# A change to a kernel

A Trainium2 kernel in raw Bass. Each change is traced through the code before it is run; then its result is given, and at the end why.

## The inputs

From the reference program:

~~~python
D_MODEL = 1024
BATCH = 1
SEQ = 256
DEPTH = 4
N_MIXERS = 3
N_FOX_LAYERS = (DEPTH + 2) // 3
N_HGRN_LAYERS = (DEPTH + 1) // 3
N_CONV_LAYERS = DEPTH // 3
FOX_HEADS = 16
FOX_HEAD_DIM = D_MODEL // FOX_HEADS
FOX_BLOCK = 128
FOX_IN_WIDTH = 3 * D_MODEL + FOX_HEADS
FORGET_BIAS_INIT = 1.0
HGRN_EXPAND = 128
HGRN_HEADS = D_MODEL // HGRN_EXPAND
HGRN_KEY_DIM = HGRN_EXPAND
HGRN_VAL_DIM = D_MODEL // HGRN_HEADS
HGRN_KEY_WIDTH = HGRN_HEADS * HGRN_KEY_DIM
HGRN_VAL_WIDTH = HGRN_HEADS * HGRN_VAL_DIM
HGRN_IN_WIDTH = 2 * HGRN_KEY_WIDTH + 2 * HGRN_VAL_WIDTH
HGRN_CHUNK = 64
CONV_WIDTH = 3
N_GROUPS = 4
EXPERTS_PER_GROUP = 8
N_EXPERTS = N_GROUPS * EXPERTS_PER_GROUP
TOP_K = 2
EXPERT_DIM = 256
DEEPNORM_ALPHA = (2 * DEPTH) ** 0.25
DEEPNORM_BETA = (8 * DEPTH) ** -0.25
LN_EPS = 1e-5
RMS_EPS = 1e-6
kernel_name = 'hybrid_fox_hgrn2_shortconv_hmoe_deepnorm'
_drawn_inputs = setup_inputs
def setup_inputs(seed: int = 0) -> dict:
    key = jax.random.key(seed)
    ks = jax.random.split(key, 22)
    d = D_MODEL
    return {
        'x': _normal(ks[0], (BATCH, SEQ, d), 1.0),
        'ln_mix_g': 1.0 + _normal(ks[1], (DEPTH, d), 0.02),
        'ln_mix_b': _normal(ks[2], (DEPTH, d), 0.02),
        'ln_ffn_g': 1.0 + _normal(ks[3], (DEPTH, d), 0.02),
        'ln_ffn_b': _normal(ks[4], (DEPTH, d), 0.02),
        'fox_w_in': _normal(ks[5], (N_FOX_LAYERS, d, FOX_IN_WIDTH), d ** -0.5),
        'fox_b_f': FORGET_BIAS_INIT + _normal(ks[6], (N_FOX_LAYERS, FOX_HEADS), 0.1),
        'fox_w_out': _normal(ks[7], (N_FOX_LAYERS, d, d), d ** -0.5 * DEEPNORM_BETA),
        'hgrn_w_in': _normal(ks[8], (N_HGRN_LAYERS, d, HGRN_IN_WIDTH), d ** -0.5),
        'hgrn_lb_logits': _normal(ks[9], (DEPTH, HGRN_KEY_WIDTH), 0.1),
        'hgrn_norm_g': 1.0 + _normal(ks[10], (N_HGRN_LAYERS, HGRN_VAL_DIM), 0.02),
        'hgrn_w_out': _normal(ks[11], (N_HGRN_LAYERS, HGRN_VAL_WIDTH, d), HGRN_VAL_WIDTH ** -0.5 * DEEPNORM_BETA),
        'conv_w_in': _normal(ks[12], (N_CONV_LAYERS, d, 3 * d), d ** -0.5),
        'conv_w': _normal(ks[13], (N_CONV_LAYERS, CONV_WIDTH, d), CONV_WIDTH ** -0.5),
        'conv_w_out': _normal(ks[14], (N_CONV_LAYERS, d, d), d ** -0.5 * DEEPNORM_BETA),
        'moe_w_group': _normal(ks[15], (DEPTH, d, N_GROUPS), d ** -0.5),
        'moe_b_group': _normal(ks[16], (DEPTH, N_GROUPS), 0.01),
        'moe_w_expert': _normal(ks[17], (DEPTH, d, N_EXPERTS), d ** -0.5),
        'moe_b_expert': _normal(ks[18], (DEPTH, N_EXPERTS), 0.01),
        'moe_w_gate': _normal(ks[19], (DEPTH, N_EXPERTS, d, EXPERT_DIM), d ** -0.5),
        'moe_w_up': _normal(ks[20], (DEPTH, N_EXPERTS, d, EXPERT_DIM), d ** -0.5),
        'moe_w_down': _normal(ks[21], (DEPTH, N_EXPERTS, EXPERT_DIM, d), EXPERT_DIM ** -0.5 * DEEPNORM_BETA),
    }
def setup_inputs(seed=0):
    import zlib
    import numpy as np
    out = dict(_drawn_inputs(seed))
    spreads = {}
    factors = {'fox_b_f': 3.877,
     'hgrn_lb_logits': 6.402,
     'hgrn_norm_g': 7.12,
     'moe_b_group': 8.0,
     'moe_b_expert': 8.0}
    for name, (base, spread) in spreads.items():
        noise = np.random.default_rng([zlib.crc32(name.encode()), seed]).standard_normal(out[name].shape)
        drawn = base * np.exp(spread * noise) if base else spread * noise
        out[name] = __import__('jax').numpy.asarray(drawn.astype(out[name].dtype))
    for name, factor in factors.items():
        out[name] = (out[name] * factor).astype(out[name].dtype)
    return out
~~~

## The kernel

This version passes the check below. Parts that the changes do not touch are left out, as marked.

~~~python
import math
from contextlib import ExitStack
import numpy as np
import concourse.bass as bass
from concourse import mybir
F32 = mybir.dt.float32
I32 = mybir.dt.int32
ACT = mybir.ActivationFunctionType
ALU = mybir.AluOpType
AX = mybir.AxisListType.X
P = 128
D = 1024
KD = D // P
T = 256
TC = T // P
DEPTH = 4
HEADS, HD = 16, 64
HH, HK = 8, 128
CW = 3
NG, EG = 4, 8
NE = NG * EG
ED = 256
FC = ED // P
HB = 512
NH = D // HB
# ... lines 26 to 28 left out
QE = 4
W = P // QE
NQ = NE // QE
NW = T // W
GU = 4
QU = GU + FC
# ... lines 35 to 40 stand in the diff
KINDS = [layer % 3 for layer in range(DEPTH)]
# ... lines 42 to 48 stand in the diff
def constants():
    i, j = np.arange(P)[:, None], np.arange(P)[None, :]
    parts = {
# ... lines 52 to 68 left out
    at, n = {}, 0
    for name, a in parts.items():
        at[name] = (n, n + a.shape[1])
# ... lines 72 to 77 stand in the diff
        self.of = {"A": 0, "V": 0}
        self.user, self.before = {}, {}
    def add(self, key, bank, drainer):
        self.no[key] = len(self.no) + 1
        self.bank[key], self.drainer[key] = bank, drainer
        self.of[drainer] += 1
        self.count[key] = self.of[drainer]
        self.before[key] = self.user.get(bank)
        self.user[bank] = key
    def mark(self, name, banks):
        self.before[name] = [self.user[b] for b in banks if b in self.user]
def plan():
    f = Fills()
    turn = [0]
    def rot(n, base=0):
        turn[0] += 1
        return base + turn[0] % n
    def transposed_x(j):
        for c in range(TC):
            for half in range(2):
                f.add(("xT", j, c, half), rot(4), "V" if (c, half) == (1, 1) else "A")
    transposed_x(-1)
# ... lines 100 to 120 stand in the diff
                f.add(("omlb", l, h), rot(8), "A")
            for h in range(NH):
                for c in range(TC):
# ... lines 124 to 161 left out
FILLS = plan()
def build(nc, a, out):
    with ExitStack() as ctx:
        def sb(name, shape, dt=F32):
            return ctx.enter_context(nc.sbuf_tensor(name, shape, dt))
        def sem(name):
            return ctx.enter_context(nc.semaphore(name))
        ring = sb("ring", [P, RING, UNIT])
        x = sb("x", [P, TC, D])
# ... lines 171 to 178 stand in the diff
        taps = sb("taps", [P, CW, KD])
        most = sb("most", [P, DEPTH], I32)
        psum = ctx.enter_context(nc.psum_tensor("psum", [P, 8, HB], F32))
        def table(name):
            return const[:, CONST_AT[name][0]:CONST_AT[name][1]]
        ident, ones, tri, strict = (table(n) for n in ("ident", "ones", "tri", "strict"))
# ... lines 185 to 187 left out
        def region(t, at, shape):
            n = int(np.prod(shape))
            v = t[:, at:at + n]
            if len(shape) == 1:
                return v
            names = "abcd"[:len(shape)]
            spec = f"p ({' '.join(names)}) -> p {' '.join(names)}"
            return v.rearrange(spec, **{k: s for k, s in zip(names[:-1], shape[:-1])})
# ... lines 196 to 220 stand in the diff
        scT = region(extra, 5120, [2, 3, P])
        square = region(extra, 5888, [TC, P])
        norm_g = region(small, 384, [HK])
        ssq = region(small, 336, [TC, HH])
# ... lines 225 to 234 stand in the diff
        silu_g = region(work, 3072, [ED])
        h_sb = region(work, 3328, [ED])
        hT = region(work, 3584, [FC + TC, P])
# ... lines 238 to 261 left out
        cmax = region(small, 236, [1])
        lb_in_sb = region(small, 240, [DEPTH, KD])
        lb_e = region(small, 272, [DEPTH, KD])
# ... lines 265 to 279 stand in the diff
        drained_by = {"A": sem("drained_act"), "V": sem("drained_dve")}
        x_ready, z_ready = sem("x_ready"), sem("z_ready")
        var_ready, seed_ready = sem("var_ready"), sem("seed_ready")
        ones_set = sem("ones_set")
        dve_step, act_step = sem("dve_step"), sem("act_step")
        lfz_ready, lfe_ready, lf_ready = sem("lfz_ready"), sem("lfe_ready"), sem("lf_ready")
        nmax_ready, p_ready = sem("nmax_ready"), sem("p_ready")
        fg_ready, log_ready = sem("fg_ready"), sem("log_ready")
        lbx_ready, lbe_ready, diag_ready = sem("lbx_ready"), sem("lbe_ready"), sem("diag_ready")
# ... lines 289 to 291 left out
        pad_set, y_conv = sem("pad_set"), sem("y_conv")
        dge_ready, ege_ready, picked_ready, most_ready = (sem(n) for n in ("dge_ready", "ege_ready", "picked_ready", "most_ready"))
        MOE = ("sel_ready", "gathered", "xw_ready", "silu_ready", "h_ready", "hT_filled", "hT_ready",
               "y_filled", "y0_ready", "y1_ready", "sel_made")
        first = {n: sem(f"{n}_1") for n in MOE}
        more = {n: sem(f"{n}_n") for n in MOE + ("combined", "shifted")}
        first["unit_used"], more["unit_used"] = unit_used, sem("unit_used_n")
        more_in = [sem(f"more_in{s}") for s in range(RING)]
# ... lines 300 to 302 left out
        def filled(key):
            return bank_filled, FILLS.no[key]
        def drained(key):
            return drained_by[FILLS.drainer[key]], FILLS.count[key]
        def bank(key, n=HB, at=0):
            return psum[:, FILLS.bank[key], at:at + n]
        def landed(n):
# ... lines 310 to 319 stand in the diff
                        return (out_half0, l + 1) if m == IN_UNITS[kind] else (z_ready, TC * (2 * l + 1))
                    name = {0: "qqkkvv", 1: "ffqqiigg", 2: "bbcchh"}[kind][m]
                    if name in "vig" or (kind == 1 and name == "f"):
# ... lines 323 to 332 left out
        def _(sp):
            w_in = {0: a["fox_w_in"], 1: a["hgrn_w_in"], 2: a["conv_w_in"]}
            w_out = {0: a["fox_w_out"], 1: a["hgrn_w_out"], 2: a["conv_w_out"]}
            def mixer(l):
                kind, j = KINDS[l], KINDS[:l].count(KINDS[l])
                for m in range(MIX_UNITS[kind]):
                    n = MIX_BASE[l] + m
                    if m < IN_UNITS[kind]:
                        col = (HGRN_ORDER[m] if kind == 1 else m) * HB
                        src = w_in[kind][j].rearrange("(p k) c -> p k c", k=KD)[:, :, col:col + HB]
                    else:
                        col = (m - IN_UNITS[kind]) * HB
                        src = w_out[kind][j].rearrange("(k p) c -> p k c", p=P)[:, :, col:col + HB]
                    dst = slot(n).rearrange("p (k c) -> p k c", k=KD)
                    if n >= RING:
                        sp.wait_ge(*used(n - RING))
# ... lines 349 to 384 stand in the diff
                experts(l)
                runs = more_path(sp, l, runs, experts_more)
                sp.wait_ge(more["unit_used"], runs * (MORE * QU) + FREE)
            for c in range(TC):
                sp.wait_ge(x_ready, TC * (2 * DEPTH - 1) + c + 1)
                sp.dma_start(out[0, c * P:(c + 1) * P, :], x[:, c, :]).then_inc(out_written, 16)
# ... lines 391 to 403 stand in the diff
                    pool.wait_ge(x_ready, TC * j)
                for g, name in enumerate(names):
                    pool.dma_start(affine[:, g, :], a[name][l].partition_broadcast(P)).then_inc(affine_in, 16)
# ... lines 407 to 417 stand in the diff
                pool.dma_start(w_router[:, :, 0:NG], a["moe_w_group"][l].rearrange("(p k) c -> p k c", k=KD)).then_inc(w_r_in, 16)
# ... lines 419 to 424 stand in the diff
                    pool.dma_start(qa[65:66, :, :], cum[0:HEADS, 0:1, :]).then_inc(cum_in, 16)
                    pool.dma_start(ka[64:65, :, :], cum[0:HEADS, 1:2, :]).then_inc(cum_in, 16)
                elif kind == 1:
                    for h in range(HH):
                        pool.wait_ge(*drained(("E", l, h, TC - 1, 1)))
# ... lines 430 to 439 left out
        def _(pe):
# ... lines 441 to 465 left out
            def weights_unit(l, n, name, m0):
                pe.wait_ge(*landed(n))
                w = slot(n).rearrange("p (k c) -> p k c", k=KD)
                for m in range(2):
                    key = (name, l, m0 + m)
                    free(key)
                    for s in range(2):
                        at = (2 * m + s) * P
                        for k in range(KD):
                            last = nc.tensor.matmul(bank(key, T, s * T), w[:, k, at:at + P], xT[:, k, :],
                                                    start=(k == 0), stop=(k == KD - 1))
                    last.then_inc(bank_filled, 1)
# ... lines 478 to 492 left out
            def output_projection(l, lhs):
                for h in range(NH):
# ... lines 495 to 497 left out
                    for c in range(TC):
                        for k in range(KD):
                            last = nc.tensor.matmul(psum[:, 4 + NH * c + h, :], lhs[:, k, c * P:(c + 1) * P], w[:, k, :],
# ... lines 501 to 503 left out
                    if h == 0:
                        last.then_inc(out_half0, 1)
            def o_transposes(l, ready):
                for c in range(TC):
                    pe.wait_ge(*ready(c))
                    for half in range(2):
                        transposes(("oT", l, c, half),
# ... lines 511 to 516 stand in the diff
                for c in range(TC):
                    for k in range(KD):
                        last = nc.tensor.matmul(bank(key, HEADS, c * HEADS), xT[:, k, c * P:(c + 1) * P], wf[:, k, :],
# ... lines 520 to 531 stand in the diff
                                 start=False, stop=True).then_inc(bank_filled, 1)
                for m in range(2):
                    tokens_unit(l, base + 4 + m, "v", m)
                pe.wait_ge(*drained(("q", l, 3)))
# ... lines 536 to 558 stand in the diff
                        pair = slice((g // 2) * P, (g // 2 + 1) * P)
                        nc.tensor.matmul(bank(key, P), pT[:, g % 2, 0:P], v_sb[:, 0, pair], start=True, stop=True)
                        nc.tensor.matmul(bank(key, P, P), pT[:, g % 2, P:T], v_sb[:, 0, pair], start=True, stop=False)
                        nc.tensor.matmul(bank(key, P, P), pT[:, g % 2, T:3 * P], v_sb[:, 1, pair],
                                         start=False, stop=True).then_inc(bank_filled, 1)
                o_transposes(l, lambda c: drained(("O", l, HEADS - 1)))
# ... lines 565 to 652 left out
            def gather(sems, n, par, half):
                pe.wait_ge(sems["sel_ready"], n + 1)
                pe.wait_ge(sems["xw_ready"], n * 2 + (half + FREE))
                for i in range(4):
                    for c in range(TC):
                        xk = x[:, c, :].rearrange("p (m k) -> p k m", k=KD)[:, 4 * half + i, :]
# ... lines 659 to 671 stand in the diff
                            rows = slice(W * e, W * (e + 1))
                            last = nc.tensor.matmul(psum[rows, 0, :].rearrange("p (t f) -> p t f", t=2),
                                                    xw[:, par, k, rows], w[:, e, kk],
                                                    start=(k == 0), stop=(k == KD - 1))
                    last.then_inc(sems["unit_used"], 1)
                if ahead:
                    gather(sems, n + 1, 1 - par, 0)
# ... lines 679 to 682 left out
                for c in range(TC):
                    last = nc.tensor.transpose(psum[:, 3, (FC + c) * P:(FC + c + 1) * P], selg[:, par, c, :], ident)
                last.then_inc(sems["hT_filled"], 1)
                if ahead:
                    gather(sems, n + 1, 1 - par, 1)
# ... lines 688 to 696 stand in the diff
                            last = nc.tensor.matmul(psum[rows, 2 + h, :], hT[:, j, rows], w[:, e, h * HB:(h + 1) * HB],
                                                    start=(j == 0), stop=(j == FC - 1))
                        if h == 0 and j == FC - 1:
                            last.then_inc(sems["y_filled"], 1)
                    last.then_inc(sems["unit_used"], 1)
                pe.wait_ge(sems["y0_ready"], n + (1 + FREE))
                pe.wait_ge(sems["y1_ready"], n + (1 + FREE))
                for c in range(TC):
                    for h in range(NH):
                        last = nc.tensor.matmul(psum[:, 4 + NH * c + h, :], hT[:, FC + c, :], y_sb[:, h * HB:(h + 1) * HB],
                                                start=False, stop=last_quad, skip_group_check=True)
                    if last_quad and sems is first:
                        last.then_inc(z_ready, 1)
# ... lines 710 to 734 stand in the diff
                wait_xT(2 * l - 1)
                if KINDS[l] == 0:
                    attention(l, KINDS[:l].count(0))
# ... lines 738 to 759 left out
                nc.tensor.matmul(bank(key, NE, 2 * NE), ones, picked[:, 1, :], start=False, stop=True).then_inc(bank_filled, 1)
                free(("moe banks", l))
                experts(l)
                runs = more_path(pe, l, runs, experts_more)
                if l < DEPTH - 1:
# ... lines 765 to 772 stand in the diff
                ins.then_inc(act_step, 1)
                act.wait_ge(act_step, steps[0])
            def drain(key, dst, src, func=ACT.Copy, **kw):
                act.wait_ge(*filled(key))
                nc.scalar.activation(dst, src, func, **kw).then_inc(drained_by["A"], 1)
# ... lines 778 to 795 left out
            def attention(l, j):
# ... lines 797 to 799 left out
                nc.scalar.activation(lf_t, lf_t, ACT.Ln, bias=1.0).then_inc(lfe_ready, 1)
                for m in range(4):
                    key = ("q", l, m)
                    act.wait_ge(*filled(key))
                    for s in range(2):
                        ins = nc.scalar.activation(qa[0:HD, 4 * m + s:4 * m + s + 3:2, :],
# ... lines 806 to 824 stand in the diff
                    for s, name in enumerate(("lb", "omlb")):
                        drain((name, l, h), lbs[:, s, h * HB:(h + 1) * HB], bank((name, l, h)))
                for h in range(NH):
                    for c in range(TC):
                        drain(("fg", l, h, c), fg[:, c, h * HB:(h + 1) * HB], bank(("fg", l, h, c)), ACT.Sigmoid)
                for m in range(4):
                    drain(("q", l, m), qT[:, 2 * m:2 * m + 2, :], bank(("q", l, m)).rearrange("p (m t) -> p m t", m=2))
# ... lines 832 to 842 left out
                for h in range(HH + 2):
# ... lines 844 to 851 left out
                    if h >= 2:
                        g = h - 2
                        act.wait_ge(*filled(("pv", l, g)))
                        act.wait_ge(ssq_ready, g)
                        for c in range(TC):
                            ins = nc.scalar.activation(square[:, c, :], bank(("pv", l, g), P, c * P), ACT.Square,
                                                       accum_out=ssq[:, c, g:g + 1])
                        ins.then_inc(ssq_ready, 1)
# ... lines 860 to 866 stand in the diff
                act.wait_ge(sems["gathered"], n * 2 + half + 1)
                nc.scalar.activation(xw[:, par, 4 * half:4 * half + 4, :], psum[:, 1, :].rearrange("p (k s) -> p k s", k=4),
                                     ACT.Copy).then_inc(sems["xw_ready"], 1)
            def quad(sems, n, par, ahead):
                act.wait_ge(sems["unit_used"], n * QU + (GU + spare(sems)))
                nc.scalar.activation(silu_g, psum[:, 0, 0:ED], ACT.Silu).then_inc(sems["silu_ready"], 1)
                if ahead:
                    tokens(sems, n + 1, 1 - par, 0)
                    tokens(sems, n + 1, 1 - par, 1)
                act.wait_ge(sems["unit_used"], n * QU + (QU + spare(sems)))
                nc.scalar.activation(y_sb[:, HB:D], psum[:, 3, :], ACT.Copy).then_inc(sems["y1_ready"], 1)
# ... lines 878 to 885 left out
            def experts_more(l, runs):
                with act.Fori(0, NW - 1) as w:
                    with act.Fori(0, NQ) as q:
                        n = runs * MORE + w * NQ + q
                        tokens(more, n, 0, 0)
                        tokens(more, n, 0, 1)
                        quad(more, n, 0, False)
# ... lines 893 to 901 stand in the diff
                    attention(l, KINDS[:l].count(0))
                elif KINDS[l] == 1:
# ... lines 904 to 916 left out
        def _(dve):
# ... lines 918 to 928 left out
                v.tensor_copy(xT[:, 4:8, P:T], bank(key).rearrange("p (k t) -> p k t", k=4)).then_inc(drained_by["V"], 1)
# ... lines 930 to 957 left out
            def attention(l, j):
# ... lines 959 to 968 left out
                for m in range(4):
                    key = ("k", l, m)
                    dve.wait_ge(*filled(key))
                    for s in range(2):
                        ins = v.tensor_copy(ka[0:HD, 4 * m + s:4 * m + s + 3:2, :],
                                            psum[HD * s:HD * (s + 1), FILLS.bank[key], :].rearrange("p (m t) -> p m t", m=2))
                    ins.then_inc(drained_by["V"], 1)
                key = ("cum", l)
                dve.wait_ge(*filled(key))
# ... lines 978 to 996 stand in the diff
                        dve.wait_ge(*filled(key))
                        for c in range(TC):
                            ins = v.tensor_scalar(o_sb[:, c, g * HD:(g + 1) * HD], bank(key, HD, c * P + (g % 2) * HD),
                                                  rsum[:, g % 2, c:c + 1], None, ALU.mult)
                        ins.then_inc(drained_by["V"], 1)
                o_drains(l)
            def lower_bounds():
                l = KINDS.index(1)
                dve.wait_ge(lb_in, 16)
                step(v.tensor_reduce(lb_m, lb_in_sb.rearrange("p r k -> p k r"), AX, ALU.max))
                v.tensor_tensor(lb_e, lb_in_sb, lb_m.unsqueeze(1).to_broadcast([P, DEPTH, KD]),
                                ALU.subtract).then_inc(lbx_ready, 1)
                dve.wait_ge(lbe_ready, 1)
                step(v.tensor_reduce(lb_s, lb_e.rearrange("p r k -> p k r"), AX, ALU.add))
                step(v.reciprocal(lb_s, lb_s))
                step(v.tensor_reduce(lb_m, lb_e[:, 1:l + 1, :].rearrange("p r k -> p k r"), AX, ALU.add))
                step(v.tensor_tensor(lb_v[:, 0, :], lb_m, lb_s, ALU.mult))
                step(v.tensor_scalar(lb_v[:, 1, :], lb_v[:, 0, :], -1.0, 1.0, ALU.mult, ALU.add))
# ... lines 1015 to 1071 left out
            def convolution(l):
                dve.wait_ge(taps_in, 16 * CW)
                dve.wait_ge(pad_set, 1)
                for m in range(4):
                    key = ("h", l, m)
# ... lines 1077 to 1083 stand in the diff
                        for k in (2 * m, 2 * m + 1):
                            z, tap = zT[:, k, w:w + T], taps[:, w, k:k + 1]
                            if w == 0:
                                ins = v.tensor_scalar(yT[:, k, :], z, tap, None, ALU.mult)
                            else:
                                ins = v.scalar_tensor_tensor(out=yT[:, k, :], in0=z, scalar=tap, in1=yT[:, k, :],
# ... lines 1090 to 1150 left out
            def quad(sems, n, ahead):
                if ahead:
                    ahead()
                dve.wait_ge(sems["silu_ready"], n + 1)
                v.tensor_tensor(h_sb, silu_g, psum[:, 0, ED:2 * ED], ALU.mult).then_inc(sems["h_ready"], 1)
                dve.wait_ge(sems["hT_filled"], n + (1 + FREE))
                v.tensor_copy(hT, psum[:, 3, :].rearrange("p (i s) -> p i s", i=FC + TC)).then_inc(sems["hT_ready"], 1)
                dve.wait_ge(sems["y_filled"], n + 1)
                v.tensor_copy(y_sb[:, 0:HB], psum[:, 2, :]).then_inc(sems["y0_ready"], 1)
# ... lines 1160 to 1169 left out
            def experts_more(l, runs):
                dve.wait_ge(z_ready, TC * (2 * l + 2))
                with dve.Fori(0, NW - 1) as w:
                    v.tensor_scalar(rank, rank, float(-W), None, ALU.add).then_inc(more["shifted"], 1)
                    with dve.Fori(0, NQ) as q:
                        n = runs * MORE + w * NQ + q
                        dve.wait_ge(more["shifted"], runs * (NW - 1) + w + 1)
                        dve.wait_ge(more["combined"], n + FREE)
                        select(more, n, q * QE, 0)
                        quad(more, n, None)
# ... lines 1180 to 1186 stand in the diff
                if KINDS[l] == 0:
                    attention(l, KINDS[:l].count(0))
                elif KINDS[l] == 1:
# ... lines 1190 to 1215 left out
~~~

## The check

Each version is built for the chip and then run in the instruction-level simulator with its race detector on. The run must end, and the outputs must be finite and agree with the reference within bounds. A version can fail by a data race, a semaphore race, a deadlock, NaN or inf, wrong values, a read of memory that it has not written, or a refusal by the build. The simulator fills memory that was never written with NaN and refuses most reads of bytes that still belong to an earlier tile.

## Change 1, to the kernel above

~~~diff
--- before.py
+++ after.py
@@ -35,6 +35,7 @@
 UNIT = 4096
 RING = 6
 assert QU % RING == 0
+EARLY = 3
 WINDOW_LIMIT = W
 MORE = (NW - 1) * NQ
 FREE = 1
@@ -42,7 +43,7 @@
 IN_UNITS = {0: 6, 1: 8, 2: 6}
 HGRN_ORDER = [2, 3, 0, 1, 4, 5, 6, 7]
 MIX_UNITS = {k: n + NH for k, n in IN_UNITS.items()}
-MIX_BASE = [sum(MIX_UNITS[k] for k in KINDS[:l]) + NQ * QU * l for l in range(DEPTH)]
+MIX_BASE = [sum(MIX_UNITS[k] for k in KINDS[:l]) + (NQ * QU - EARLY) * l for l in range(DEPTH)]
 MOE_BASE = [MIX_BASE[l] + MIX_UNITS[KINDS[l]] for l in range(DEPTH)]
 LEVELS = [64, 32, 16, 8, 4, 2, 1]
 NL = len(LEVELS) + 1
@@ -72,6 +73,8 @@
         n += a.shape[1]
     return np.concatenate([np.asarray(a, np.float32) for a in parts.values()], 1), at
 CONST, CONST_AT = constants()
+EARLY_AT = 6160
+O_AT = EARLY_AT + UNIT
 class Fills:
     def __init__(self):
         self.no, self.bank, self.drainer, self.count = {}, {}, {}, {}
@@ -100,21 +103,22 @@
     for l in range(DEPTH):
         kind = KINDS[l]
         if kind == 0:
-            f.add(("f", l), rot(8), "V")
             for name, drainer in (("q", "A"), ("k", "V")):
                 for m in range(4):
                     f.add((name, l, m), rot(8), drainer)
+                if name == "q":
+                    f.add(("f", l), rot(8), "V")
             f.add(("cum", l), rot(8), "V")
             for h in range(NH):
                 for c in range(TC):
                     f.add(("v", l, h, c), rot(8), "A")
-            for h in range(HEADS + 2):
+            for h in range(HEADS + 3):
                 if h < HEADS:
                     f.add(("S", l, h), rot(8), "V")
-                if 1 <= h <= HEADS:
-                    f.add(("PT", l, h - 1), rot(8), "A")
-                if h >= 2:
-                    f.add(("O", l, h - 2), rot(8), "V")
+                if 2 <= h < HEADS + 2:
+                    f.add(("PT", l, h - 2), rot(8), "A")
+                if h >= 3:
+                    f.add(("O", l, h - 3), rot(8), "V")
         elif kind == 1:
             for h in range(NH):
                 f.add(("lb", l, h), rot(8), "A")
@@ -171,8 +175,8 @@
         xT = sb("xT", [P, KD, T])
         affine = sb("affine", [P, 2, D])
         const = sb("const", [P, CONST.shape[1]])
-        work = sb("work", [P, 12288])
-        extra = sb("extra", [P, 6144])
+        work = sb("work", [P, EARLY_AT + EARLY * UNIT])
+        extra = work[:, O_AT + TC * D:]
         small = sb("small", [P, 512])
         w_router = sb("w_router", [P, KD, NG + NE])
         b_router = sb("b_router", [P, DEPTH, NG + NE])
@@ -196,25 +200,24 @@
         qa = region(work, 0, [HEADS, T])
         ka = region(work, 4096, [HEADS, T])
         v_sb = region(work, 8192, [TC, D])
-        o_sb = region(work, 10240, [TC, D])
-        sm = region(extra, 0, [2, 384])
-        pexp = region(extra, 768, [2, 384])
-        pT = region(extra, 1536, [2, 384])
-        cum = region(extra, 2304, [2, T])
-        lf = region(extra, 2816, [TC, HEADS])
-        lf_t = region(extra, 2848, [TC, HEADS])
-        lf_z = region(extra, 2880, [TC, HEADS])
-        wf = region(extra, 3072, [KD, HEADS])
-        bf = region(extra, 3200, [HEADS])
-        nmax = region(extra, 2944, [2, TC])
-        psums = region(extra, 3216, [HEADS, TC])
-        rsum = region(extra, 2952, [2, TC])
+        o_sb = region(work, O_AT, [TC, D])
+        cum = region(work, O_AT, [2, T])
+        lf = region(work, O_AT + 512, [TC, HEADS])
+        lf_t = region(work, O_AT + 544, [TC, HEADS])
+        lf_z = region(work, O_AT + 576, [TC, HEADS])
+        wf = region(work, 5504, [KD, HEADS])
+        bf = region(work, 5632, [HEADS])
+        sm = region(extra, 0, [3, 384])
+        pT = region(extra, 1152, [2, 384])
+        psums = region(extra, 1920, [HEADS, TC])
+        nmax = region(extra, 1952, [3, TC])
+        rsum = region(extra, 1958, [2, TC])
         qT = region(work, 0, [HH, T])
         kT = region(work, 2048, [HH, T])
         fg = region(work, 4096, [TC, D])
         i_sb = region(work, 6144, [TC, D])
         sg_sb = region(work, 8192, [TC, D])
-        lbs = region(work, 10240, [2, D])
+        lbs = region(work, O_AT, [2, D])
         lb_diag = region(work, 6144, [2, KD, P])
         qk = region(extra, 0, [2, TC, NL, P])
         masked = region(extra, 4096, [NL, P])
@@ -225,10 +228,9 @@
         ssq_t = region(small, 352, [TC, HH])
         rms = region(small, 368, [TC, HH])
         bT = region(work, 0, [KD, T])
-        cT = region(work, 2048, [KD, T])
-        yT = region(work, 4096, [KD, T])
         PADT = T + CW - 1
-        zT = region(work, 6144, [KD, PADT])
+        zT = region(work, 2048, [KD, PADT])
+        yT = region(work, 2048 + KD * PADT, [KD, T])
         xw = region(work, 0, [2, KD, P])
         sel = region(work, 2048, [2, TC, P])
         selg = region(work, 2560, [2, TC, P])
@@ -265,15 +267,16 @@
         lb_m = region(small, 304, [KD])
         lb_s = region(small, 312, [KD])
         lb_v = region(small, 320, [2, KD])
-        picked = region(extra, 0, [TC, NE])
-        gates = region(extra, 64, [TC, NE])
-        rank = region(extra, 128, [TC, NE])
-        a1 = region(extra, 192, [TC, NE])
-        a2 = region(extra, 256, [TC, NE])
-        le = region(extra, 320, [TC, NE])
+        picked = region(work, 5120, [TC, NE])
+        gates = region(work, 5184, [TC, NE])
+        rank = region(work, 5248, [TC, NE])
+        a1 = region(work, 5312, [TC, NE])
+        a2 = region(work, 5376, [TC, NE])
+        le = region(work, 5440, [TC, NE])
         const_in, x_in, b_in, w_r_in, wf_in, taps_in, lb_in, cum_in, norm_in = (
             sem(n) for n in ("const_in", "x_in", "b_in", "w_r_in", "wf_in", "taps_in", "lb_in", "cum_in", "norm_in"))
-        affine_in = sem("affine_in")
+        affine_in, tables_in = sem("affine_in"), sem("tables_in")
+        early_in = [sem(f"early_in{s}") for s in range(EARLY)]
         unit_in = [sem(f"unit_in{s}") for s in range(RING)]
         unit_used, out_half0 = sem("unit_used"), sem("out_half0")
         bank_filled = sem("bank_filled")
@@ -310,10 +313,12 @@
             return unit_in[n % RING], 32 * (n // RING + 1)
         def slot(n):
             return ring[:, n % RING, :]
+        def early_slot(u):
+            return region(work, EARLY_AT + u * UNIT, [UNIT])
         def used(n):
             for l in range(DEPTH):
-                if MOE_BASE[l] <= n < MOE_BASE[l] + NQ * QU:
-                    return unit_used, NQ * QU * l + n - MOE_BASE[l] + 1
+                if MOE_BASE[l] <= n < MOE_BASE[l] + NQ * QU - EARLY:
+                    return unit_used, NQ * QU * l + n - MOE_BASE[l] + EARLY + 1
                 if MIX_BASE[l] <= n < MOE_BASE[l]:
                     m, kind = n - MIX_BASE[l], KINDS[l]
                     if m >= IN_UNITS[kind]:
@@ -349,36 +354,54 @@
                     for g in range(2):
                         sp.dma_start(dst[:, 4 * g:4 * g + 4, :],
                                      src[:, 4 * g:4 * g + 4, :]).then_inc(unit_in[n % RING], 16)
-            def quad_unit(l, e0, u, s, into):
+            def quad_unit(l, e0, u, to, into, more=0):
                 if u < GU:
-                    dst = ring[:, s, :].rearrange("p (t e k) -> p t e k", t=2, e=QE)
+                    dst = to.rearrange("p (t e k) -> p t e k", t=2, e=QE)
                     step = KD // GU * ED
                     for t, w in enumerate((a["moe_w_gate"], a["moe_w_up"])):
-                        src = w[l, bass.ds(e0, QE)].rearrange("e (p k) f -> p e (k f)", p=P)
+                        src = w[l, more:][bass.ds(e0, QE)].rearrange("e (p k) f -> p e (k f)", p=P)
                         sp.dma_start(dst[:, t], src[:, :, u * step:(u + 1) * step]).then_inc(into, 16)
                 else:
-                    dst = ring[:, s, :].rearrange("p (e c) -> p e c", e=QE)
-                    for g in range(2):
-                        src = a["moe_w_down"][l, bass.ds(e0 + 2 * g, 2)].rearrange("e (j p) c -> p j e c", p=P)
+                    dst = to.rearrange("p (e c) -> p e c", e=QE)
+                    for g in (1, 0):
+                        src = a["moe_w_down"][l, more:][bass.ds(e0 + 2 * g, 2)].rearrange("e (j p) c -> p j e c", p=P)
                         sp.dma_start(dst[:, 2 * g:2 * g + 2], src[:, u - GU]).then_inc(into, 16)
+            def early_unit(l, u):
+                if KINDS[l] == 1:
+                    sp.wait_ge(*filled(("oT", l, TC - 1, 1)))
+                elif KINDS[l] == 0 and u < 2:
+                    sp.wait_ge(*filled(("O", l, HEADS - 1) if u == 0 else ("oT", l, TC - 1, 1)))
+                quad_unit(l, 0, u, early_slot(u), early_in[u])
             def experts(l):
-                for u in range(QU):
-                    n = MOE_BASE[l] + u
+                of = [(v + EARLY) % QU for v in range(QU)]
+                early_unit(l, EARLY - 1)
+                for v in range(QU):
+                    n = MOE_BASE[l] + v
+                    if v == QU - NH:
+                        for u in range(EARLY - 1):
+                            early_unit(l, u)
                     sp.wait_ge(*used(n - RING))
-                    quad_unit(l, 0, u, n % RING, unit_in[n % RING])
-                with sp.Fori(1, NQ) as q:
-                    for u in range(QU):
-                        s = (MOE_BASE[l] + u) % RING
-                        sp.wait_ge(unit_used, q * QU + (NQ * QU * l + u + 1 - RING))
-                        quad_unit(l, q * QE, u, s, unit_in[s])
+                    quad_unit(l, 0 if of[v] >= EARLY else QE, of[v], slot(n), unit_in[n % RING])
+                def turn(q, units):
+                    e0 = q * QE
+                    for v in units:
+                        s = (MOE_BASE[l] + v) % RING
+                        sp.wait_ge(unit_used, q * QU + (NQ * QU * l + v + EARLY + 1 - RING))
+                        quad_unit(l, e0, of[v], ring[:, s, :], unit_in[s], 0 if of[v] >= EARLY else QE)
+                with sp.Fori(1, NQ - 1) as q:
+                    turn(q, range(QU))
+                turn(NQ - 1, range(QU - EARLY))
             def experts_more(l, runs):
                 sp.wait_ge(unit_used, NQ * QU * (l + 1))
                 with sp.Fori(0, NW - 1) as w:
                     with sp.Fori(0, NQ) as q:
                         sp.wait_ge(more["unit_used"], runs * (MORE * QU) + w * (NQ * QU) + q * QU + FREE)
                         for u in range(QU):
-                            s = (MOE_BASE[l] + u) % RING
-                            quad_unit(l, q * QE, u, s, more_in[s])
+                            s = (MOE_BASE[l] - EARLY + u) % RING
+                            quad_unit(l, q * QE, u, ring[:, s, :], more_in[s])
+            sp.dma_start(x[:], a["x"][0].rearrange("(c p) d -> p c d", p=P)).then_inc(x_in, 16)
+            tables = CONST_AT["ident"][0]
+            sp.dma_start(const[:, tables:], a["const"][:, tables:]).then_inc(const_in, 16)
             runs = 0
             for l in range(DEPTH):
                 mixer(l)
@@ -391,13 +414,14 @@
             sp.wait_ge(out_written, 16 * TC)
         @block.gpsimd
         def _(pool):
-            pool.dma_start(lb_in_sb, a["hgrn_lb_logits"].rearrange("r (p k) -> p r k", k=KD)).then_inc(lb_in, 16)
-            pool.dma_start(b_router[:, :, 0:NG], a["moe_b_group"].partition_broadcast(P)).then_inc(b_in, 16)
-            pool.dma_start(b_router[:, :, NG:], a["moe_b_expert"].partition_broadcast(P)).then_inc(b_in, 16)
-            pool.dma_start(norm_g, a["hgrn_norm_g"][0].partition_broadcast(P)).then_inc(norm_in, 16)
-            for w in range(CW):
-                pool.dma_start(taps[:, w, :], a["conv_w"][0, w].rearrange("(k p) -> p k", p=P),
-                               allow_slow_non_contiguous=True).then_inc(taps_in, 16)
+            def small_loads():
+                pool.dma_start(lb_in_sb, a["hgrn_lb_logits"].rearrange("r (p k) -> p r k", k=KD)).then_inc(lb_in, 16)
+                pool.dma_start(b_router[:, :, 0:NG], a["moe_b_group"].partition_broadcast(P)).then_inc(b_in, 16)
+                pool.dma_start(b_router[:, :, NG:], a["moe_b_expert"].partition_broadcast(P)).then_inc(b_in, 16)
+                pool.dma_start(norm_g, a["hgrn_norm_g"][0].partition_broadcast(P)).then_inc(norm_in, 16)
+                for w in range(CW):
+                    pool.dma_start(taps[:, w, :], a["conv_w"][0, w].rearrange("(k p) -> p k", p=P),
+                                   allow_slow_non_contiguous=True).then_inc(taps_in, 16)
             def load_affine(j):
                 l, names = j // 2, (("ln_mix_g", "ln_mix_b"), ("ln_ffn_g", "ln_ffn_b"))[j % 2]
                 if j:
@@ -407,11 +431,11 @@
             for l in range(DEPTH):
                 kind, j = KINDS[l], KINDS[:l].count(KINDS[l])
                 if kind == 0:
-                    if j:
-                        pool.wait_ge(*filled(("f", l - 3)))
-                        pool.wait_ge(drained_by["V"], FILLS.count[("f", l - 3)])
                     pool.dma_start(wf, a["fox_w_in"][j].rearrange("(p k) c -> p k c", k=KD)[:, :, 3 * D:]).then_inc(wf_in, 16)
                     pool.dma_start(bf, a["fox_b_f"][j].partition_broadcast(P)).then_inc(wf_in, 16)
+                if l == 0:
+                    pool.wait_ge(*landed(0))
+                    small_loads()
                 load_affine(2 * l)
                 if l:
                     pool.wait_ge(*filled(("logits", l - 1)))
@@ -419,6 +443,7 @@
                 pool.dma_start(w_router[:, :, NG:], a["moe_w_expert"][l].rearrange("(p k) c -> p k c", k=KD)).then_inc(w_r_in, 16)
                 if kind == 0:
                     nc.gpsimd.memset(qa[64:66, :, :], 1.0).then_inc(ones_set, 1)
+                    pool.wait_ge(*drained(("f", l)))
                     nc.gpsimd.memset(ka[64:66, :, :], 1.0).then_inc(ones_set, 1)
                     pool.wait_ge(ones_set, 2 * (j + 1))
                     pool.wait_ge(*drained(("cum", l)))
@@ -511,6 +536,8 @@
                                    [o_sb[:, c, (4 * half + i) * P:(4 * half + i + 1) * P] for i in range(4)])
             def attention(l, j):
                 base = MIX_BASE[l]
+                for m in range(2):
+                    weights_unit(l, base + m, "q", 2 * m)
                 key = ("f", l)
                 free(key)
                 pe.wait_ge(wf_in, 32 * (j + 1))
@@ -520,12 +547,11 @@
                                                 start=(k == 0), stop=(k == KD - 1))
                 last.then_inc(bank_filled, 1)
                 for m in range(2):
-                    weights_unit(l, base + m, "q", 2 * m)
-                for m in range(2):
                     weights_unit(l, base + 2 + m, "k", 2 * m)
                 key = ("cum", l)
                 free(key)
                 pe.wait_ge(lf_ready, j + 1)
+                pe.wait_ge(tables_in, 16)
                 nc.tensor.matmul(psum[0:HEADS, FILLS.bank[key], 0:T], lf[:, 0, :],
                                  const[:, CONST_AT["tri"][0]:CONST_AT["ones"][1]], start=True, stop=False)
                 nc.tensor.matmul(psum[0:HEADS, FILLS.bank[key], P:T], lf[:, 1, :], tri,
@@ -536,23 +562,23 @@
                 pe.wait_ge(*drained(("k", l, 3)))
                 pe.wait_ge(*drained(("v", l, 1, 1)))
                 pe.wait_ge(cum_in, 32 * (j + 1))
-                for h in range(HEADS + 2):
+                for h in range(HEADS + 3):
                     if h < HEADS:
                         key = ("S", l, h)
                         free(key)
                         nc.tensor.matmul(bank(key, P), qa[0:66, h, 0:P], ka[0:66, h, 0:P], start=True, stop=True)
                         nc.tensor.matmul(bank(key, T, P), qa[0:66, h, P:T], ka[0:66, h, :],
                                          start=True, stop=True).then_inc(bank_filled, 1)
-                    if 1 <= h <= HEADS:
-                        g = h - 1
+                    if 2 <= h < HEADS + 2:
+                        g = h - 2
                         key = ("PT", l, g)
                         free(key)
                         pe.wait_ge(p_ready, j * HEADS + g + 1)
                         for i in range(3):
-                            last = nc.tensor.transpose(bank(key, P, i * P), pexp[:, g % 2, i * P:(i + 1) * P], ident)
+                            last = nc.tensor.transpose(bank(key, P, i * P), sm[:, g % 3, i * P:(i + 1) * P], ident)
                         last.then_inc(bank_filled, 1)
-                    if h >= 2:
-                        g = h - 2
+                    if h >= 3:
+                        g = h - 3
                         key = ("O", l, g)
                         free(key)
                         pe.wait_ge(*drained(("PT", l, g)))
@@ -659,13 +685,12 @@
                         last = nc.tensor.matmul(psum[:, 1, i * P:(i + 1) * P], xk, sel[:, par, c, :],
                                                 start=(c == 0), stop=(c == TC - 1))
                 last.then_inc(sems["gathered"], 1)
-            def quad(sems, n, par, unit0, ready, ahead, last_quad):
+            def quad(sems, n, par, slots, ahead, last_quad):
                 pe.wait_ge(sems["xw_ready"], n * 2 + (2 + FREE))
                 pe.wait_ge(sems["h_ready"], n + FREE)
                 for u in range(GU):
-                    s = (unit0 + u) % RING
-                    pe.wait_ge(*ready(s))
-                    w = ring[:, s, :].rearrange("p (t e k f) -> p e k t f", t=2, e=QE, f=ED)
+                    pe.wait_ge(*slots[u][1])
+                    w = slots[u][0].rearrange("p (t e k f) -> p e k t f", t=2, e=QE, f=ED)
                     for kk in range(KD // GU):
                         k = u * (KD // GU) + kk
                         for e in range(QE):
@@ -688,9 +713,8 @@
                 pe.wait_ge(sems["hT_ready"], n + 1)
                 pe.wait_ge(sems["y0_ready"], n + FREE)
                 for j in range(FC):
-                    s = (unit0 + GU + j) % RING
-                    pe.wait_ge(*ready(s))
-                    w = ring[:, s, :].rearrange("p (e c) -> p e c", e=QE)
+                    pe.wait_ge(*slots[GU + j][1])
+                    w = slots[GU + j][0].rearrange("p (e c) -> p e c", e=QE)
                     for h in range(NH):
                         for e in range(QE):
                             rows = slice(W * e, W * (e + 1))
@@ -710,25 +734,26 @@
                 if sems is more:
                     last.then_inc(more["combined"], 1)
             def experts(l):
-                fills = [MOE_BASE[l] // RING + ((MOE_BASE[l] + u) % RING < MOE_BASE[l] % RING) for u in range(QU)]
-                of_slot = {(MOE_BASE[l] + u) % RING: fills[u] for u in range(QU)}
+                unit0 = MOE_BASE[l] - EARLY
+                def in_ring(at, i=None):
+                    return [(slot(at + u), landed(at + u) if i is None else (landed(at + u)[0], i * 64 + landed(at + u)[1]))
+                            for u in range(QU)]
                 gather(first, l * NQ, 0, 0)
                 gather(first, l * NQ, 0, 1)
+                early = [(early_slot(u), (early_in[u], 32 * (l + 1))) for u in range(EARLY)]
+                quad(first, l * NQ, 0, early + in_ring(unit0)[EARLY:], True, False)
                 with pe.Fori(0, NQ // 2 - 1) as i:
-                    for par in range(2):
-                        quad(first, i * 2 + (l * NQ + par), par, MOE_BASE[l],
-                             lambda s: (unit_in[s], i * 64 + 32 * (of_slot[s] + par + 1)), True, False)
-                for par in range(2):
-                    q = NQ - 2 + par
-                    quad(first, l * NQ + q, par, MOE_BASE[l],
-                         lambda s: (unit_in[s], 32 * (of_slot[s] + q + 1)), par == 0, par == 1)
+                    for p in range(2):
+                        quad(first, i * 2 + (l * NQ + 1 + p), 1 - p, in_ring(unit0 + (1 + p) * QU, i), True, False)
+                quad(first, l * NQ + NQ - 1, 1, in_ring(unit0 + (NQ - 1) * QU), False, True)
             def experts_more(l, runs):
                 with pe.Fori(0, NW - 1) as w:
                     with pe.Fori(0, NQ) as q:
                         n = runs * MORE + w * NQ + q
                         gather(more, n, 0, 0)
                         gather(more, n, 0, 1)
-                        quad(more, n, 0, MOE_BASE[l], lambda s: (more_in[s], n * 32 + 32), False, True)
+                        at = [(MOE_BASE[l] - EARLY + u) % RING for u in range(QU)]
+                        quad(more, n, 0, [(ring[:, s, :], (more_in[s], n * 32 + 32)) for s in at], False, True)
             x_transposes(-1)
             runs = 0
             for l in range(DEPTH):
@@ -765,8 +790,6 @@
                     x_transposes(2 * l + 1)
         @block.scalar
         def _(act):
-            act.dma_start(x[:], a["x"][0].rearrange("(c p) d -> p c d", p=P)).then_inc(x_in, 16)
-            act.dma_start(const[:], a["const"]).then_inc(const_in, 16)
             steps = [0]
             def step(ins):
                 steps[0] += 1
@@ -806,19 +829,23 @@
                                                    psum[HD * s:HD * (s + 1), FILLS.bank[key], :].rearrange("p (m t) -> p m t", m=2),
                                                    ACT.Copy, scale=HD ** -0.5)
                     ins.then_inc(drained_by["A"], 1)
+                if l == 0:
+                    act.wait_ge(lbx_ready, 1)
+                    nc.scalar.activation(lb_e, lb_e, ACT.Exp).then_inc(lbe_ready, 1)
                 for h in range(NH):
                     for c in range(TC):
                         drain(("v", l, h, c), v_sb[:, c, h * HB:(h + 1) * HB], bank(("v", l, h, c)))
-                for h in range(HEADS + 1):
+                for h in range(HEADS + 2):
+                    if h >= 2:
+                        drain(("PT", l, h - 2), pT[:, h % 2, :], bank(("PT", l, h - 2), 3 * P))
                     if h < HEADS:
                         act.wait_ge(nmax_ready, j * HEADS + h + 1)
                         for c in range(TC):
                             cols = slice(0, P) if c == 0 else slice(P, 3 * P)
-                            ins = nc.scalar.activation(pexp[:, h % 2, cols], sm[:, h % 2, cols], ACT.Exp, scale=-1.0,
-                                                       bias=nmax[:, h % 2, c:c + 1], accum_out=psums[:, h, c:c + 1])
+                            e = sm[:, h % 3, cols]
+                            ins = nc.scalar.activation(e, e, ACT.Exp, scale=-1.0,
+                                                       bias=nmax[:, h % 3, c:c + 1], accum_out=psums[:, h, c:c + 1])
                         ins.then_inc(p_ready, 1)
-                    if h >= 1:
-                        drain(("PT", l, h - 1), pT[:, (h - 1) % 2, :], bank(("PT", l, h - 1), 3 * P))
                 o_drains(l)
             def hgrn(l):
                 for h in range(NH):
@@ -860,7 +887,8 @@
                 inverse_roots(ssq, ssq_t, rms, ssqe_ready, 1, rms_seed)
                 o_drains(l)
             def convolution(l):
-                for name, to in (("b", bT), ("c", cT)):
+                act.wait_ge(pad_set, 1)
+                for name, to in (("b", bT), ("c", zT[:, :, CW - 1:PADT])):
                     for m in range(4):
                         drain((name, l, m), to[:, 2 * m:2 * m + 2, :], bank((name, l, m)).rearrange("p (m t) -> p m t", m=2))
             def tokens(sems, n, par, half):
@@ -893,9 +921,10 @@
             for sems in (first, more):
                 act.sem_inc(sems["xw_ready"], FREE)
                 act.sem_inc(sems["y1_ready"], FREE)
-            act.wait_ge(lbx_ready, 1)
-            nc.scalar.activation(lb_e, lb_e, ACT.Exp).then_inc(lbe_ready, 1)
             x_drains(-1)
+            act.wait_ge(*landed(0))
+            tables = CONST_AT["ident"][0]
+            act.dma_start(const[:, 0:tables], a["const"][:, 0:tables]).then_inc(tables_in, 16)
             runs = 0
             for l in range(DEPTH):
                 if KINDS[l] == 0:
@@ -978,19 +1007,21 @@
                 c16 = psum[0:HEADS, FILLS.bank[key], 0:T]
                 v.tensor_copy(cum[0:HEADS, 0, :], c16)
                 v.tensor_scalar(cum[0:HEADS, 1, :], c16, -1.0, None, ALU.mult).then_inc(drained_by["V"], 1)
-                for h in range(HEADS + 2):
+                if l == 0:
+                    lower_bounds()
+                for h in range(HEADS + 3):
                     if h < HEADS:
                         key = ("S", l, h)
                         dve.wait_ge(*filled(key))
-                        if h >= 2:
-                            dve.wait_ge(p_ready, j * HEADS + h - 1)
-                        s = sm[:, h % 2, :]
+                        if h >= 3:
+                            dve.wait_ge(*filled(("PT", l, h - 3)))
+                        s = sm[:, h % 3, :]
                         v.tensor_tensor(s, causal, bank(key, 3 * P), ALU.subtract).then_inc(drained_by["V"], 1)
                         dve.wait_ge(*drained(key))
-                        v.tensor_reduce(nmax[:, h % 2, 0:1], s[:, 0:P], AX, ALU.min)
-                        v.tensor_reduce(nmax[:, h % 2, 1:2], s[:, P:3 * P], AX, ALU.min).then_inc(nmax_ready, 1)
-                    if h >= 2:
-                        g = h - 2
+                        v.tensor_reduce(nmax[:, h % 3, 0:1], s[:, 0:P], AX, ALU.min)
+                        v.tensor_reduce(nmax[:, h % 3, 1:2], s[:, P:3 * P], AX, ALU.min).then_inc(nmax_ready, 1)
+                    if h >= 3:
+                        g = h - 3
                         key = ("O", l, g)
                         dve.wait_ge(p_ready, j * HEADS + g + 1)
                         step(v.reciprocal(rsum[:, g % 2, :], psums[:, g, :]))
@@ -1077,7 +1108,8 @@
                     two = slice(2 * m, 2 * m + 2)
                     dve.wait_ge(*drained(("c", l, m)))
                     dve.wait_ge(*filled(key))
-                    v.tensor_tensor(zT[:, two, CW - 1:PADT], bank(key).rearrange("p (m t) -> p m t", m=2), cT[:, two, :],
+                    v.tensor_tensor(zT[:, two, CW - 1:PADT], bank(key).rearrange("p (m t) -> p m t", m=2),
+                                    zT[:, two, CW - 1:PADT],
                                     ALU.mult).then_inc(drained_by["V"], 1)
                     dve.wait_ge(*drained(key))
                     for w in range(CW):
@@ -1180,7 +1212,6 @@
             for sems in (first, more):
                 dve.sem_inc(sems["h_ready"], FREE)
                 dve.sem_inc(sems["y0_ready"], FREE)
-            lower_bounds()
             x_drains(-1)
             runs = 0
             for l in range(DEPTH):
~~~

### Trace

1. The hunks, in diff order.
 - `EARLY = 3`; `MIX_BASE` counts 45 ring units per MoE instead of 48; `EARLY_AT = 6160`, `O_AT = 10256`.
 - `plan`: `f` moves after `q`; PT lags S by 2 and O by 3.
 - SBUF: `extra` becomes the tail of `work`; attention, HGRN, conv and router regions move; `pexp` and `cT` vanish; `sm` and `nmax` get three slots.
 - New semaphores `tables_in`, `early_in`; `used` gets an offset.
 - SP: `quad_unit`, `early_unit`, a rotated unit order, loads of x and the `ident` part of const.
 - Pool: small loads wait for `landed(0)`; the wait before `wf` goes; `ka` memset waits for `f`.
 - PE: `f` after `q`, a `tables_in` wait, the new attention loop, quads given slot lists.
 - ACT: the x load leaves, the const load shrinks to `const[:, 0:tables]` after `landed(0)`, Exp of `lb_e` moves, exp in place, `c` drained into `zT`.
 - DVE: `lower_bounds` moves into attention(0); `sm` waits; conv multiply in place.

2. Space. `work` is 6160 + 3·4096 = 18448 floats against 12288 + 6144 = 18432, so growth is 64 bytes. `extra` starts at 10256 + 2048 = 12304 and keeps 6144 floats. HGRN's `square` ends at 6144 exactly. The views fit.

3. Early slots: 6160–10256, 10256–14352, 14352–18448. In attention, `rsum` ends at 12304 + 1962 = 14266, so slot 2 is untouched and needs no wait there. Slot 0 covers part of `ka` and all of `v_sb` from 8192 on: `("O", l, HEADS - 1)` filled means all PE reads are over. Slot 1 covers `o_sb`, `sm`, `pT`: the wait is `("oT", l, TC - 1, 1)`, whose transposes need every O drain. HGRN waits for the last oT for each slot. Conv regions end at 2048 + 8·258 + 2048 = 6160, so the slots start where `yT` ends. Previous-layer PE reads: SP has passed `unit_used` near 48·l in `mixer(l)` before it.

4. Could the `wf` load at layer 3 land on live bytes, since its wait is gone? `wf`/`bf` take 5504–5648. The conv `yT` is 4112–6160 and does cover them. Pool reaches layer 3 after layer 2's body; the layer-2 tail lies in omitted lines, but a `load_affine(5)` there waits `x_ready` ≥ 10, which means the mixer norm of layer 2 is over and `yT` was read. In the MoE, `le` ends at 5440 + 64 = 5504, so the router tables stop just short. Other MoE regions in omitted lines cannot be checked.

5. `wf` also lies in `ka`. PE reads it for `f`; `k` drains come after `f` is filled, as PE issues q, f, k and matmuls complete in program order. The memset of `ka[64:66]` now follows `pool.wait_ge(*drained(("f", l)))`, and that drain is the one the former code used before reloading `wf` and `bf`. That closes the overlap.

6. `cum` (10256–10768), `lf`, `lf_t`, `lf_z` (to 10864) sit under `o_sb`. The first `o_sb` write follows O 0 filled; PE had `cum_in` ≥ 32(j+1) and had run the cum matmul first. Closed.

7. Could q before f stall? ACT's `Ln` precedes the q drains in program order, so f must fill with q undrained. Turns: xT uses 4, q takes banks 5, 6, 7, 0, f bank 1, k 2, 3, 4, 5. Only k3 needs q0 drained. f fills, DVE and ACT make lf, q drains, k3 goes. cum takes bank 6 after q1. The plan and PE agree in order.

8. `lower_bounds` after cum on DVE; ACT waits `lbx_ready` between q and v drains. cum needs no v drain, so DVE arrives; `lb_in` comes from pool after `landed(0)`, and SP issues unit 0 without a wait. Does it write `lb_diag` over `ka`? Its printed lines write only `small`, and `lb_diag` aliased the old `ka` too. No cycle.

9. Attention trips. h=0: S0, exp 0 after nmax 1. h=2: S2, PT0 after `p_ready` 1. h=3: DVE waits PT0 filled (PE's trip 2), then rewrites sm[0]; PE issues S3, PT1, O0. ACT at h=3 drains PT1 to pT[1], then exp 3. h=18: O15 only. pT: PT(g) fills in trip g+2, O(g−2) in trip g+1, so the overwritten half was read. nmax[h%3] is free because PT(h−3) needed exp h−3.

10. Banks, 8 fills back: S(h) takes PT(h−5)'s, PT(h−2) takes O(h−6)'s, O(h−3) takes S(h−2)'s. All are drained in earlier trips. V order S(h), O(h−3) matches DVE; A order is PT alone. In-place exp may overwrite sm while DVE reduces it? `nmax_ready` is on the second reduce, and VectorE is strict FIFO; the former code relied on the same increment for the first half of nmax. An equal in/out pattern on ACT is one stream. PE reads after `p_ready`.

11. Ring. `of` = 3,4,5,0,1,2. Units 0–2 are quad 0's u 3–5; units 3–5 are quad 1's u 0–2 (`QE`). Turn q=1..6: units 6q+v, with `more=QE` giving quad q+1; at q=6 the slice of `w[l, 4:]` is rows 24–28 of 28. Turn 7 sends three. 6 + 36 + 3 = 45. The wait is q·6 + 48l + v + 3 + 1 − 6, the same as `used(n - RING)`.

12. PE: quad 0 takes three early slots and units MOE_BASE..+2. Loop i=0..2, p=0,1: quads 1–6, parity 1−p, +64 per two quads = 12 units = two rounds. Quad 7 has parity 1. `early_in[u]` reaches 32(l+1), one unit per layer. v=4 waits `out_half0`, after oT, so the early waits before it block nothing needed. The overflow path uses the same rotated slots on both sides.

13. Const: the part before `ident` arrives by ACT after `landed(0)`. PE waits `tables_in` before tri/ones; DVE's `causal` read follows S filled, thus the same wait. A further waiter on `landed(0)` is met only by unit 0's two DMAs, since unit 6 needs unit 0 used.

14. Conv: `c` goes to `zT[:, :, CW - 1:PADT]` after `pad_set`; DVE waits `drained(("c", l, m))` and multiplies over the identical pattern with one PSUM input. The pad memset's place is omitted; `zT` now overlaps old MoE buffers, and `load_affine(4)` waiting `x_ready` ≥ 8 is printed before the kind branches.

15. No fault is found. The riskiest new access is the `wf`/`bf` load at layer 3 into bytes 5504–5648 of `work`, closed by `pool.wait_ge(x_ready, TC * j)` in layer 2's affine loads and `le` ending at 5504; omitted lines leave some doubt. The forecast is a pass.

Verdict before the run: it passes the check (chance of passing: 82 in 100).

### Result

The version passed the check.

## Why change 1 passed

A near version failed with a data race:

~~~text
RaceCondition: Single-core race (core 0)
READ(work) without proper synchronization with prior op WRITE(work) that updates early_in0 to 32, but this READ only waited on early_in0 >= 0. The prior op is SDMA packets on HWDGE queue of SP (qSPDynamicHW) engines 0,1,2,3,4,5,6,7,8,9,10,11,12,13,14,15 (#29 on engine 0).
Prior Instruction I-88 :  SP DMACopy out=[dt.float32@work_set+8208:[[18448, 128], [512, 4], [1, 512]]] in=[dt.float32@in_moe_w_up_set:[[2048, 128], [262144, 4], [1, 512]]] queue=qSPDynamicHW mode=Copy oob_is_err=True cce_op=AluOpType.bypass single_packet=False ant_dge_precooked=True  update:S[early_in0]+=16
[cut]
~~~

From that version to this one (the hunks that bear on the fault; 9 others are left out):

~~~diff
--- before.py
+++ after.py
@@ -75,4 +75,5 @@
 CONST, CONST_AT = constants()
 EARLY_AT = 6160
+O_AT = EARLY_AT + UNIT
 class Fills:
     def __init__(self):
@@ -176,5 +177,5 @@
         const = sb("const", [P, CONST.shape[1]])
         work = sb("work", [P, EARLY_AT + EARLY * UNIT])
-        extra = work[:, 12288:]
+        extra = work[:, O_AT + TC * D:]
         small = sb("small", [P, 512])
         w_router = sb("w_router", [P, KD, NG + NE])
@@ -200,9 +201,9 @@
         ka = region(work, 4096, [HEADS, T])
         v_sb = region(work, 8192, [TC, D])
-        o_sb = region(work, 10240, [TC, D])
-        cum = region(work, 10240, [2, T])
-        lf = region(work, 10752, [TC, HEADS])
-        lf_t = region(work, 10784, [TC, HEADS])
-        lf_z = region(work, 10816, [TC, HEADS])
+        o_sb = region(work, O_AT, [TC, D])
+        cum = region(work, O_AT, [2, T])
+        lf = region(work, O_AT + 512, [TC, HEADS])
+        lf_t = region(work, O_AT + 544, [TC, HEADS])
+        lf_z = region(work, O_AT + 576, [TC, HEADS])
         wf = region(work, 5504, [KD, HEADS])
         bf = region(work, 5632, [HEADS])
~~~

The place that could most easily have broken is the seam between early slot 0 and `o_sb`. Slot 0 holds floats 6160 to 10256 of `work`, and in a fox layer its load waits only for `("O", l, HEADS - 1)` to fill. That orders PE's reads of `ka` and `v_sb`, but `o_sb` is still being drained by DVE and then read by the `oT` transposes. `O_AT = EARLY_AT + UNIT` = 10256 starts `o_sb` where the slot ends; slot 1, which covers `o_sb`, waits for the last `oT`.

The near version had `o_sb = region(work, 10240, [TC, D])`, so 16 floats lay in slot 0. The DMA in the message starts at 8208 and writes four runs of 512, up to 10256, which crosses 10240. The printed part of the message does not name the reader; it is likely a PE transpose of `o_sb`, chunk 0, which has no reason to wait on `early_in0`. With `o_sb` moved by 16 floats, `extra` had to follow to 12304.

The deciding rule is the checker's, seen in the message: a compute engine's read of bytes a DMA writes must be ordered after that DMA's completion, as by a wait on its semaphore, or be known complete when the DMA is issued. The Trainium skill likewise makes the full completion count the author's ordering.

The trace in hindsight. The forecast was right. Step 3 decided it: it gave slot 0 as 6160–10256, placed `o_sb` under slot 1, and matched each slot to its wait. It did not single out the seam at 10256, and step 15 called the `wf` load the riskiest access instead.

No argument of the trace is false, but step 15 has a wrong unit: 5504–5648 are floats of `work`, as in step 4, not bytes.

Step 4 (the layer tail), step 13 (which tables come before `ident`) and step 14 (the pad memset) rested on left-out lines. The pass settles those doubts for the simulated run, not for a chip.

To carry over. When DMA prefetch slots are laid over live SBUF regions, compare each slot's end with the start of the next region in elements, and check that the slot's wait covers the last reader of every region it touches, even by a few elements.
